# A change to a kernel

A Trainium2 kernel in Tile. Each change is traced through the code before it is run; then its result is given, and at the end why.

## The inputs

From the reference program:

~~~python
D_MODEL = 2048
BATCH = 1
SEQ = 512
DEPTH = 1
CHUNK = 64
Q_BLOCK = 128
D_MIX = D_MODEL
D_ATTN = D_MIX // 2
D_SSM = D_MIX - D_ATTN
N_HEADS = 8
DV = D_ATTN // N_HEADS
DK = DV // 2
SSM_CH = 16
SSM_GROUPS = D_SSM // SSM_CH
SSM_STATE = 64
D_FF = 5632
CONV_W = 3
PLE_DIM = 256
LN_EPS = 1e-5
NEG_INF = -1e30
DEEPNORM_ALPHA = (2.0 * DEPTH) ** 0.25
DEEPNORM_BETA = (8.0 * DEPTH) ** -0.25
D_IN = 2 * D_ATTN + 2 * D_ATTN + D_ATTN + D_SSM
kernel_name = "hybrid_diffattn_s5_convffn_deepnorm"
~~~

The reference program's inputs, by name, type and shape:

~~~text
x: float32 [1, 512, 2048]
p: float32 [1, 1, 512, 256]
ln_in_g: float32 [2048]
ln_in_b: float32 [2048]
w_in: float32 [1, 2048, 4096]
lambda_q1: float32 [1, 64]
lambda_k1: float32 [1, 64]
lambda_q2: float32 [1, 64]
lambda_k2: float32 [1, 64]
g_subln: float32 [1, 128]
a_re: float32 [1, 64, 64]
a_im: float32 [1, 64, 64]
log_dt: float32 [1, 64]
b_re: float32 [1, 64, 64, 16]
b_im: float32 [1, 64, 64, 16]
c_re: float32 [1, 64, 16, 64]
c_im: float32 [1, 64, 16, 64]
d_skip: float32 [1, 1024]
w_glu: float32 [1, 1024, 1024]
b_glu: float32 [1, 1024]
w_o: float32 [1, 2048, 2048]
ln1_g: float32 [1, 2048]
ln1_b: float32 [1, 2048]
w_up: float32 [1, 2048, 11264]
conv_w: float32 [1, 3, 11264]
conv_b: float32 [1, 11264]
w_down: float32 [1, 5632, 2048]
w_ple: float32 [1, 256, 2048]
w_pg: float32 [1, 2048, 2048]
b_pg: float32 [1, 2048]
ln2_g: float32 [1, 2048]
ln2_b: float32 [1, 2048]
~~~

## The kernel

This version passes the check below. Parts that the changes do not touch are left out, as marked.

~~~python
import math
from contextlib import ExitStack
import numpy as np
import concourse.bass as bass
import concourse.tile as tile
from concourse import mybir
F32 = mybir.dt.float32
F32R = mybir.dt.float32r
I32 = mybir.dt.int32
AF = mybir.ActivationFunctionType
ALU = mybir.AluOpType
AX = mybir.AxisListType
PSUM = bass.MemoryType.PSUM
DRAM = bass.MemoryType.DRAM
P = 128
S = 512
D = 2048
NK = D // P
NH = 8
# ... lines 20 to 23 left out
G = 64
NS = 64
C = 16
TS = 8
KC = S // TS
GB = 4
EPS = 1e-5
# ... lines 31 to 34 left out
class Kernel:
    def __init__(self, tc, a):
        self.tc, self.nc, self.a = tc, tc.nc, a
    def pool(self, stack, name, **kw):
        return stack.enter_context(self.tc.tile_pool(name=name, bufs=1, **kw))
    def ps(self, tag, name=None):
        return self.pp.tile([P, S], F32, name=name or tag, tag=tag, bufs=self.ps_bufs[tag])
    def split(self, H, L, src):
        self.nc.scalar.copy(out=H, in_=src)
        self.nc.vector.tensor_tensor(out=L, in0=src, in1=H.bitcast(F32), op=ALU.subtract)
    def piece(self, src):
        raw = self.wp.tile([P, 1024], F32, name="raw", tag="raw", bufs=4)
        self.nc.sync.dma_start(out=raw, in_=src)
        H = self.wp.tile([P, 1024], F32R, name="wh", tag="wh", bufs=3)
        L = self.wp.tile([P, 1024], F32R, name="wl", tag="wl", bufs=3)
        self.split(H, L, raw)
        return H, L
    def mm3(self, ps, sH, sL, mH, mL, start, stop):
        mm = self.nc.tensor.matmul
        mm(ps, lhsT=sH, rhs=mH, start=start, stop=False)
        mm(ps, lhsT=sH, rhs=mL, start=False, stop=False)
        mm(ps, lhsT=sL, rhs=mH, start=False, stop=stop)
    def chan_tile(self, srcs, X, nk=NK):
        ps = self.ps("mm")
        for hf in range(nk // 8):
            H, L = self.piece(srcs[hf])
            for kk in range(8):
                k = hf * 8 + kk
                s = slice(kk * P, kk * P + P)
                self.mm3(ps, H[:, s], L[:, s], X[:, 0, k], X[:, 1, k], k == 0, k == nk - 1)
        return ps
    def tok_chunk(self, srcs, X, ks, width=512):
        per = 1024 // width
        pss = [self.ps("mm") for _ in range(4)]
        n = len(ks)
        for i in range(0, n, per):
            H, L = self.piece(srcs[i // per])
            for kk in range(per):
                k = ks[i + kk]
                m = slice(kk * width, kk * width + width)
                for t in range(4):
                    s = slice(t * P, t * P + P)
                    self.mm3(pss[t][:, :width], X[:, 0, k, s], X[:, 1, k, s], H[:, m], L[:, m],
                             i + kk == 0, i + kk == n - 1)
        return pss
    def ln_rows(self, x, g, b):
        nc = self.nc
        st = self.small.tile([P, 4, 6], F32, name="lnst", tag="lnst", bufs=2)
        for c in range(4):
            nc.vector.bn_stats(out=st[:, c], in_=x[:, c * 512:(c + 1) * 512])
        mv = self.small.tile([P, 2], F32, name="lnmv", tag="lnmv", bufs=2)
        nc.vector.bn_aggr(out=mv, in_=st)
        rs = self.small.tile([P, 1], F32, name="lnrs", tag="lnrs", bufs=2)
        nc.gpsimd.tensor_scalar(out=rs, in0=mv[:, 1:2], scalar1=EPS, scalar2=None, op0=ALU.add)
        nc.gpsimd.tensor_tensor(out=rs, in0=rs, in1=self.mhalf, op=ALU.pow)
        nc.vector.scalar_tensor_tensor(out=x, in0=x, scalar=mv[:, 0:1], in1=g, op0=ALU.subtract, op1=ALU.mult)
        nc.vector.scalar_tensor_tensor(out=x, in0=x, scalar=rs, in1=b, op0=ALU.mult, op1=ALU.add)
    def to_T(self, x, t, X, nk=NK, tag="tr"):
        for j in range(0, nk, 4):
            n = min(4, nk - j)
            tr = self.ps(tag).rearrange("p (a b) -> p a b", b=P)
            for i in range(n):
                self.nc.tensor.transpose(tr[:, i], x[:, (j + i) * P:(j + i + 1) * P], self.ident)
            s = slice(t * P, t * P + P)
            self.split(X[:, 0, j:j + n, s], X[:, 1, j:j + n, s], tr[:, :n])
    def build(self):
        tc, nc, a = self.tc, self.nc, self.a
        with ExitStack() as es:
            cst = self.cst = self.pool(es, "cst")
            self.small = self.pool(es, "small")
            self.wp = self.pool(es, "wp")
            big = self.pool(es, "big")
            dr = self.pool(es, "dr", space=DRAM)
            self.T = big.tile([P, 2, NK, S], F32R, name="T")
            self.h_d = dr.tile([P, 4, D], F32, name="h_d")
            self.ple_d = dr.tile([4, 4, P, S], F32, name="ple_d")
            self.mix_d = dr.tile([NH, P, 2, S], F32R, name="mix_d")
            self.u_d = dr.tile([TS, C * G, KC], F32, name="u_d")
            self.x_d = dr.tile([P, G, KC], F32, name="x_d")
# ... lines 114 to 119 stand in the diff
            self.mhalf = cst.tile([P, 1], F32, name="mhalf")
            nc.gpsimd.memset(self.mhalf, -0.5)
            with ExitStack() as e1:
                self.pp = self.pool(e1, "pp0", space=PSUM)
                self.ps_bufs = {"mm": 4, "sc": 4}
# ... lines 125 to 136 stand in the diff
                with ExitStack() as e2:
                    self.acc = self.pool(e2, "accp", reuse_waits="tile").tile([P, 4, D], F32, name="acc")
                    self.out_proj()
                    self.ple_gate()
                    self.ffn()
    def start(self):
        nc, a = self.nc, self.a
        with ExitStack() as es:
            sp = self.pool(es, "start")
            h = sp.tile([P, 4, D], F32, name="h")
            g = sp.tile([P, D], F32, name="ling")
            b = sp.tile([P, D], F32, name="linb")
            p = sp.tile([P, 4, PLE], F32, name="p")
            pT = sp.tile([P, 2, PLE // P, S], F32R, name="pT")
# ... lines 151 to 156 left out
            for t in range(4):
                self.to_T(p[:, t], t, pT, nk=2, tag="sc")
            for c in range(4):
                pss = self.tok_chunk([a["w_ple"][c]], pT, range(2))
                for t in range(4):
                    o = sp.tile([P, S], F32, name="pleo", tag="pleo", bufs=3)
                    nc.scalar.copy(out=o, in_=pss[t])
                    nc.sync.dma_start(out=self.ple_d[c, t], in_=o)
            for t in range(4):
# ... lines 166 to 196 stand in the diff
        v.tensor_scalar(out=out, in0=out, scalar1=MAGIC, scalar2=None, op0=ALU.subtract)
    def exp_(self, out, x):
        v = self.nc.vector
        n, t, i = (self.tmp(j) for j in range(3))
        v.tensor_scalar(out=x, in0=x, scalar1=-87.0, scalar2=88.0, op0=ALU.max, op1=ALU.min)
# ... lines 202 to 210 stand in the diff
        v.tensor_scalar(out=ii, in0=ii, scalar1=23, scalar2=None, op0=ALU.logical_shift_left)
        v.scalar_tensor_tensor(out=out, in0=t, scalar=1.0, in1=i, op0=ALU.add, op1=ALU.mult)
    def sincos_(self, s_out, c_out, x):
        v = self.nc.vector
        n, m, z, s, c, e = (self.tmp(j) for j in range(6))
        self.round_(n, x, 2.0 / math.pi)
        for d in (1.5703125, 4.837512969970703125e-4, 7.54978995489188216e-8):
# ... lines 218 to 233 stand in the diff
        v.tensor_scalar(out=e, in0=e, scalar1=4.0, scalar2=None, op0=ALU.is_equal)
        v.tensor_tensor(out=A, in0=A, in1=e, op=ALU.subtract)
# ... lines 236 to 241 stand in the diff
        v.tensor_tensor(out=c_out, in0=A, in1=c, op=ALU.mult)
        v.tensor_tensor(out=e, in0=B, in1=s, op=ALU.mult)
        v.tensor_tensor(out=c_out, in0=c_out, in1=e, op=ALU.subtract)
    def tmp(self, j):
        return self.tmps[:, j]
    def ssm_tables(self):
        nc, a, v, q = self.nc, self.a, self.nc.vector, self.nc.gpsimd
        t = self.tab
        par = t.tile([P, 3, G], F32, name="par")
        nc.sync.dma_start(out=par[:, 0], in_=a["log_dt"].partition_broadcast(P))
        nc.sync.dma_start(out=par[:, 1:3], in_=a["a"])
        sgn = self.sgn = t.tile([P, 1], F32, name="sgn")
        nc.vector.memset(sgn[0:NS], -1.0)
        nc.vector.memset(sgn[NS:P], 1.0)
        Pr = self.Pr = t.tile([P, TS + 1, G], F32, name="Pr")
        Pi = self.Pi = t.tile([P, TS + 1, G], F32, name="Pi")
# ... lines 258 to 264 stand in the diff
        self.tmps = sp.tile([P, 8, G], F32, name="tmps")
# ... lines 266 to 276 stand in the diff
        den, e, f = self.tmp(0), self.tmp(1), self.tmp(2)
        v.tensor_tensor(out=den, in0=ar, in1=ar, op=ALU.mult)
# ... lines 279 to 284 stand in the diff
        v.tensor_tensor(out=e, in0=nr, in1=ar, op=ALU.mult)
        v.tensor_tensor(out=f, in0=li, in1=ai, op=ALU.mult)
        v.tensor_tensor(out=e, in0=e, in1=f, op=ALU.add)
        v.tensor_tensor(out=cr, in0=e, in1=den, op=ALU.mult)
        v.tensor_tensor(out=e, in0=li, in1=ar, op=ALU.mult)
# ... lines 290 to 295 stand in the diff
        def cmul(orr, oi, ar_, ai_, br_, bi_, n):
            t1, t2 = x[:, 0, :n], x[:, 1, :n]
            q.tensor_tensor(out=t1, in0=ar_, in1=br_, op=ALU.mult)
            q.tensor_tensor(out=t2, in0=ai_, in1=bi_, op=ALU.mult)
            q.tensor_tensor(out=orr, in0=t1, in1=t2, op=ALU.subtract)
            q.tensor_tensor(out=t1, in0=ar_, in1=bi_, op=ALU.mult)
            q.tensor_tensor(out=t2, in0=ai_, in1=br_, op=ALU.mult)
            q.tensor_tensor(out=oi, in0=t1, in1=t2, op=ALU.add)
        n = 1
        while n < TS:
# ... lines 306 to 314 stand in the diff
                v.tensor_copy(out=self.l8[r, 0, k], in_=Pr[r, TS, gs])
                v.tensor_scalar(out=self.l8[r, 1, k], in0=Pi[r, TS, gs], scalar1=2.0 * k - 1.0, scalar2=None, op0=ALU.mult)
        q.tensor_scalar(out=Qi, in0=Qi, scalar1=sgn, scalar2=None, op0=ALU.mult)
        msgn = self.tmps[:, 3, 0:1]
# ... lines 319 to 372 stand in the diff
        XS = sp.tile([P, 2, G // 2, KC + 1], F32, name="XS")
        for gh in range(2):
            for ri in range(2):
                nc.sync.dma_start(out=XS[gh * NS:gh * NS + NS, ri, :, 1:], in_=self.x_d[ri * NS:ri * NS + NS, gh * 32:gh * 32 + 32])
# ... lines 377 to 382 stand in the diff
            for r in range(2):
# ... lines 384 to 420 stand in the diff
        nc.sync.dma_start(out=gsl, in_=a["g_subln"])
        nc.vector.tensor_scalar(out=gsl, in0=gsl, scalar1=1.0 - LAM_INIT, scalar2=None, op0=ALU.mult)
        lv = ap.tile([P, 4, 64], F32, name="lv")
        for i in range(4):
            nc.sync.dma_start(out=lv[:, i], in_=a["lams"][i].partition_broadcast(P))
        le = ap.tile([P, 4], F32, name="le")
        for i in range(2):
            nc.vector.tensor_tensor(out=lv[:, i], in0=lv[:, i], in1=lv[:, 2 + i], op=ALU.mult)
            nc.vector.reduce_sum(out=le[:, i:i + 1], in_=lv[:, i], axis=AX.X)
        nc.scalar.activation(out=le[:, 0:2], in_=le[:, 0:2], func=AF.Exp)
        nc.vector.tensor_tensor(out=le[:, 2:3], in0=le[:, 1:2], in1=le[:, 0:1], op=ALU.subtract)
# ... lines 432 to 529 stand in the diff
            gp = self.pool(es, "ln1", reuse_waits="tile")
            g = gp.tile([P, D], F32, name="ln1g")
            b = gp.tile([P, D], F32, name="ln1b")
# ... lines 533 to 535 left out
            for c in range(4):
                pss = self.tok_chunk(a["w_o"][c], self.T, range(NK))
                cs = slice(c * 512, c * 512 + 512)
                for t in range(4):
                    nc.vector.scalar_tensor_tensor(out=acc[:, t, cs], in0=acc[:, t, cs], scalar=ALPHA, in1=pss[t], op0=ALU.mult, op1=ALU.add)
            for t in range(4):
                self.ln_rows(acc[:, t], g, b)
                self.to_T(acc[:, t], t, self.T, tag="mm")
    def ple_gate(self):
        nc, a, acc = self.nc, self.a, self.acc
        with ExitStack() as es:
            gp = self.pool(es, "pg", reuse_waits="tile")
            bp = gp.tile([P, D], F32, name="bpg")
            nc.sync.dma_start(out=bp, in_=a["b_pg"].partition_broadcast(P))
            for c in range(4):
                pss = self.tok_chunk(a["w_pg"][c], self.T, range(NK))
                cs = slice(c * 512, c * 512 + 512)
                for t in range(4):
                    pl = gp.tile([P, S], F32, name="pl", tag="pl", bufs=4)
                    nc.sync.dma_start(out=pl, in_=self.ple_d[c, t])
                    sg = gp.tile([P, S], F32, name="sgp", tag="sgp", bufs=3)
                    nc.vector.tensor_tensor(out=sg, in0=pss[t], in1=bp[:, cs], op=ALU.add)
                    nc.scalar.activation(out=sg, in_=sg, func=AF.Sigmoid)
                    nc.gpsimd.tensor_tensor(out=sg, in0=sg, in1=pl, op=ALU.mult)
                    nc.vector.scalar_tensor_tensor(out=acc[:, t, cs], in0=acc[:, t, cs], scalar=ALPHA, in1=sg, op0=ALU.mult, op1=ALU.add)
    def ffn(self):
        nc, a, acc = self.nc, self.a, self.acc
        with ExitStack() as es:
            fp = self.pool(es, "ffn", reuse_waits="tile")
            cw = fp.tile([P, 4, 2 * NFT], F32, name="cw")
            nc.sync.dma_start(out=cw, in_=a["conv"])
            F = fp.tile([P, 2, max(FBLK), S], F32R, name="F")
            j0 = 0
            for nb in FBLK:
                for j in range(nb):
                    c = []
                    for w in range(2):
                        jj = j0 + j + NFT * w
                        ps = self.chan_tile(a["w_up"][jj], self.T)
# ... lines 575 to 582 left out
                for c in range(4):
                    pss = self.tok_chunk([a["w_down"][(j0 + k) // 2, c] for k in range(0, nb, 2)], F, range(nb))
                    cs = slice(c * 512, c * 512 + 512)
# ... lines 586 to 588 left out
        with ExitStack() as es:
            gp = self.pool(es, "ln2", reuse_waits="tile")
# ... lines 591 to 597 left out
def _chan(w):
    K, N = w.shape
    return w.reshape(K // 1024, 8, P, N // P, P).transpose(3, 0, 2, 1, 4).reshape(N // P, K // 1024, P, 1024)
def _tok(w, width=512):
    K, N = w.shape
    per = 1024 // width
    return w.reshape(K // P // per, per, P, N // width, width).transpose(3, 0, 2, 1, 4).reshape(N // width, K // P // per, P, 1024)
def prepare(x):
# ... lines 606 to 633 left out
    bc = np.stack([np.concatenate(z) for z in ((br, bi), (bi, br), (cr, ci), (ci, cr))], 1)
# ... lines 635 to 653 left out
~~~

## The check

Each version is built for the chip and then run in the instruction-level simulator with its race detector on. The run must end, and the outputs must be finite and agree with the reference within bounds. A version can fail by a data race, a semaphore race, a deadlock, NaN or inf, wrong values, a read of memory that it has not written, or a refusal by the build. The simulator fills memory that was never written with NaN and refuses most reads of bytes that still belong to an earlier tile. Tile gives a tile its slot at its first write; tiles of one tag take their slots in the order in which the code first writes them, while other ready work may be reordered; a deadlock over slots is found when the kernel is built. The race detector takes semaphore waits and drains, with what follows from them, as order. Queue order serves between TensorE's matmuls and transposes, except in the row-tile case below; on another engine it does not order a compute instruction's write after an earlier compute instruction's read, whatever the distance. It also counts as data races, when nothing orders them, two engines on one PSUM bank and 32-partition quadrant, reads included; two matmuls from different row tiles of one tiling mode into one bank and quadrant; and two Pool instructions in which different Q7 cores both read or both write the same 16 partitions, the cores being counted from each operand's start partition. A wait on an engine's compute instruction covers its earlier compute instructions. Most reads of SBUF or PSUM bytes last written under another tensor's name are refused, padding included.

## Change 1, to the kernel above

~~~diff
--- before.py
+++ after.py
@@ -114,6 +114,7 @@
             self.s_d = dr.tile([P, 2, G // 2, KC + 1], F32, name="s_d")
             self.cp_d = dr.tile([P, G, TS * C], F32, name="cp_d")
             self.m_d = dr.tile([TS, C, G, TS * C], F32, name="m_d")
+            self.bt_d = dr.tile([P, G, P], F32, name="bt_d")
             self.y_d = dr.tile([TS, C * G, KC], F32, name="y_d")
             self.ident = cst.tile([P, P], F32, name="ident")
             nc.sync.dma_start(out=self.ident, in_=a["ident"])
@@ -125,12 +126,9 @@
                 self.start()
             with ExitStack() as e1:
                 self.pp = self.pool(e1, "ppA", space=PSUM, reuse_waits="tile")
-                self.ps_bufs = {"mm": 2, "sc": 3, "tr": 3}
-                self.project_u()
-                with ExitStack() as e2:
-                    bg = self.background()
-                    self.attention(e2, bg)
-                    self.glu()
+                self.ps_bufs = {"mm": 2, "sc": 2, "tr": 4}
+                with ExitStack() as e2, tc.manual_schedule():
+                    self.mixer(e2)
             with ExitStack() as e1:
                 self.pp = self.pool(e1, "ppC", space=PSUM, reuse_waits="tile")
                 self.ps_bufs = {"mm": 8}
@@ -166,31 +164,98 @@
                 self.ln_rows(h[:, t], g, b)
                 nc.sync.dma_start(out=self.h_d[:, t], in_=h[:, t])
                 self.to_T(h[:, t], t, self.T, tag="sc")
-    def project_u(self):
-        nc, a = self.nc, self.a
-        with ExitStack() as es:
-            up = self.pool(es, "up", reuse_waits="tile")
-            for k in range(8):
-                ps = self.chan_tile(a["w_u"][k], self.T)
-                o = up.tile([P, TS, KC], F32, name="uo", tag="uo", bufs=2)
-                nc.scalar.copy(out=o, in_=ps.rearrange("p (k s) -> p s k", s=TS))
-                nc.sync.dma_start(out=self.u_d[:, k * P:(k + 1) * P].rearrange("s p k -> p s k"), in_=o)
+    def side(self, gen, delay=0):
+        self.sides.append([self.slot + delay, gen])
+    def tick(self):
+        for x in list(self.sides):
+            if x[0] <= self.slot:
+                try:
+                    x[0] = self.slot + (next(x[1]) or 1)
+                except StopIteration:
+                    self.sides.remove(x)
+        self.slot += 1
+    def fetch(self, i, splits):
+        q = self.queue
+        while self.n_dma < min(len(q), i + 5):
+            raw = self.wp.tile([P, 1024], F32, name="raw", tag="raw", bufs=4)
+            self.nc.sync.dma_start(out=raw, in_=q[self.n_dma])
+            self.raws.append(raw)
+            self.n_dma += 1
+        while splits and self.n_split < min(len(q), i + splits):
+            H = self.wp.tile([P, 1024], F32R, name="wh", tag="wh", bufs=3)
+            L = self.wp.tile([P, 1024], F32R, name="wl", tag="wl", bufs=3)
+            self.split(H, L, self.raws.pop(0))
+            self.parts.append((H, L))
+            self.n_split += 1
+    def slot_tile(self, X, nk=NK):
+        ps = None
+        for hf in range(nk // 8):
+            i = self.n_used
+            for c in range(2):
+                self.fetch(i, 2 + c)
+                self.tick()
+                if ps is None:
+                    ps = self.ps("mm")
+                H, L = self.parts[0]
+                for kk in range(4 * c, 4 * c + 4):
+                    k = hf * 8 + kk
+                    s = slice(kk * P, kk * P + P)
+                    self.mm3(ps, H[:, s], L[:, s], X[:, 0, k], X[:, 1, k], k == 0, k == nk - 1)
+            self.parts.pop(0)
+            self.n_used += 1
+        return ps
+    def mixer(self, es):
+        nc, a, T = self.nc, self.a, self.T
+        self.sides, self.slot = [], 0
+        self.raws, self.parts = [], []
+        self.n_dma = self.n_split = self.n_used = 0
+        self.queue = [a["w_u"][k][i] for k in range(8) for i in range(2)]
+        self.queue += [a["w_" + n][h][i] for h in range(NH) for n in "kqv" for i in range(2)]
+        self.queue += [a["w_glu"][k][0] for k in range(8)]
+        self.u_done = self.y_done = False
+        with self.tc.using_default_side("right"):
+            self.ap = self.pool(es, "attn", reuse_waits="tile")
+        self.side(self.background())
+        for k in range(8):
+            ps = self.slot_tile(T)
+            self.side(self.put_u(k, ps))
+        self.attention()
+        self.glu()
+        while self.sides:
+            self.tick()
+        self.gp.release()
+    def put_u(self, k, ps):
+        nc = self.nc
+        o = self.ap.tile([P, TS, KC], F32, name="uo", tag="vT", bufs=2)
+        nc.scalar.copy(out=o, in_=ps.rearrange("p (k s) -> p s k", s=TS))
+        yield 1
+        nc.sync.dma_start(out=self.u_d[:, k * P:(k + 1) * P].rearrange("s p k -> p s k"), in_=o)
+        self.u_done = k == 7
     def background(self):
         with ExitStack() as es:
             self.tab = self.pool(es, "tab", reuse_waits="tile")
             with ExitStack() as e1:
+                self.sp = self.pool(e1, "ssm0", reuse_waits="tile")
+                yield from self.ssm_tables()
+            with ExitStack() as e1:
                 self.sp = self.pool(e1, "ssm1", reuse_waits="tile")
-                self.ssm_tables()
-                yield
-                yield from self.ssm_in()
+                yield from self.ssm_kernels()
+            while not self.u_done:
+                yield 1
+            yield 2
             with ExitStack() as e1:
                 self.sp = self.pool(e1, "ssm2", reuse_waits="tile")
+                yield from self.ssm_in()
+                yield 2
+            with ExitStack() as e1:
+                self.sp = self.pool(e1, "ssm2b", reuse_waits="tile")
                 yield from self.ssm_scan()
             with ExitStack() as e1:
                 self.sp = self.pool(e1, "ssm3", reuse_waits="tile")
                 yield from self.ssm_out()
         self.gp = self.tc.alloc_tile_pool(name="glu", bufs=1, reuse_waits="tile")
         yield from self.gelu()
+        self.y_done = True
     def round_(self, out, x, scale):
         v = self.nc.vector
         v.tensor_scalar(out=out, in0=x, scalar1=scale, scalar2=MAGIC, op0=ALU.mult, op1=ALU.add)
@@ -202,9 +267,11 @@
         self.round_(n, x, 1.4426950408889634)
         v.scalar_tensor_tensor(out=x, in0=n, scalar=-0.693359375, in1=x, op0=ALU.mult, op1=ALU.add)
         v.scalar_tensor_tensor(out=x, in0=n, scalar=2.12194440e-4, in1=x, op0=ALU.mult, op1=ALU.add)
+        yield
         v.tensor_scalar(out=t, in0=x, scalar1=1.0 / 5040, scalar2=None, op0=ALU.mult)
         for c in (1.0 / 720, 1.0 / 120, 1.0 / 24, 1.0 / 6, 0.5, 1.0):
             v.scalar_tensor_tensor(out=t, in0=t, scalar=c, in1=x, op0=ALU.add, op1=ALU.mult)
+        yield
         ii = i.bitcast(I32)
         v.tensor_scalar(out=n, in0=n, scalar1=127.0, scalar2=None, op0=ALU.add)
         v.tensor_copy(out=ii, in_=n)
@@ -218,16 +285,19 @@
             v.scalar_tensor_tensor(out=x, in0=n, scalar=-d, in1=x, op0=ALU.mult, op1=ALU.add)
         self.round_(m, n, 0.25)
         v.scalar_tensor_tensor(out=m, in0=m, scalar=-4.0, in1=n, op0=ALU.mult, op1=ALU.add)
+        yield
         v.tensor_tensor(out=z, in0=x, in1=x, op=ALU.mult)
         v.tensor_scalar(out=s, in0=z, scalar1=-1.9515295891e-4, scalar2=8.3321608736e-3, op0=ALU.mult, op1=ALU.add)
         v.tensor_tensor(out=s, in0=s, in1=z, op=ALU.mult)
         v.scalar_tensor_tensor(out=s, in0=s, scalar=-1.6666654611e-1, in1=z, op0=ALU.add, op1=ALU.mult)
         v.scalar_tensor_tensor(out=s, in0=s, scalar=1.0, in1=x, op0=ALU.add, op1=ALU.mult)
+        yield
         v.tensor_scalar(out=c, in0=z, scalar1=2.443315711809948e-5, scalar2=-1.388731625493765e-3, op0=ALU.mult, op1=ALU.add)
         v.tensor_tensor(out=c, in0=c, in1=z, op=ALU.mult)
         v.scalar_tensor_tensor(out=c, in0=c, scalar=4.166664568298827e-2, in1=z, op0=ALU.add, op1=ALU.mult)
         v.scalar_tensor_tensor(out=c, in0=c, scalar=-0.5, in1=z, op0=ALU.add, op1=ALU.mult)
         v.tensor_scalar(out=c, in0=c, scalar1=1.0, scalar2=None, op0=ALU.add)
+        yield
         A, B = z, n
         v.tensor_tensor(out=e, in0=m, in1=m, op=ALU.mult)
         v.tensor_scalar(out=A, in0=e, scalar1=0.0, scalar2=None, op0=ALU.is_equal)
@@ -236,6 +306,7 @@
         v.tensor_scalar(out=B, in0=m, scalar1=1.0, scalar2=None, op0=ALU.is_equal)
         v.tensor_scalar(out=e, in0=m, scalar1=-1.0, scalar2=None, op0=ALU.is_equal)
         v.tensor_tensor(out=B, in0=B, in1=e, op=ALU.subtract)
+        yield
         v.tensor_tensor(out=s_out, in0=A, in1=s, op=ALU.mult)
         v.tensor_tensor(out=e, in0=B, in1=c, op=ALU.mult)
         v.tensor_tensor(out=s_out, in0=s_out, in1=e, op=ALU.add)
@@ -258,7 +329,6 @@
         Qr = self.Qr = t.tile([P, TS, G], F32, name="Qr")
         Qi = self.Qi = t.tile([P, TS, G], F32, name="Qi")
         self.l8 = t.tile([P, 2, 2, G // 2], F32, name="l8")
-        self.idn = t.tile([C, C], F32, name="idn")
         self.dsk = t.tile([C, G], F32, name="dsk")
         nc.sync.dma_start(out=self.dsk, in_=a["d_skip"])
         sp = self.sp
@@ -266,11 +336,12 @@
         w = sp.tile([P, 6, G], F32, name="w")
         dt, ar, ai = w[:, 0], par[:, 1], par[:, 2]
         mag, th, sn, cs = w[:, 1], w[:, 2], w[:, 3], w[:, 4]
-        self.exp_(dt, par[:, 0])
+        yield 2
+        yield from self.exp_(dt, par[:, 0])
         v.tensor_tensor(out=th, in0=dt, in1=ar, op=ALU.mult)
-        self.exp_(mag, th)
+        yield from self.exp_(mag, th)
         v.tensor_tensor(out=th, in0=dt, in1=ai, op=ALU.mult)
-        self.sincos_(sn, cs, th)
+        yield from self.sincos_(sn, cs, th)
         lr, li = Pr[:, 1], Pi[:, 1]
         v.tensor_tensor(out=lr, in0=mag, in1=cs, op=ALU.mult)
         v.tensor_tensor(out=li, in0=mag, in1=sn, op=ALU.mult)
@@ -279,6 +350,7 @@
         v.tensor_tensor(out=e, in0=ai, in1=ai, op=ALU.mult)
         v.tensor_tensor(out=den, in0=den, in1=e, op=ALU.add)
         v.reciprocal(out=den, in_=den)
+        yield
         nr = w[:, 5]
         v.tensor_scalar(out=nr, in0=lr, scalar1=1.0, scalar2=None, op0=ALU.subtract)
         cr, ci = Qr[:, TS - 1], Qi[:, TS - 1]
@@ -290,6 +362,7 @@
         v.tensor_tensor(out=f, in0=nr, in1=ai, op=ALU.mult)
         v.tensor_tensor(out=e, in0=e, in1=f, op=ALU.subtract)
         v.tensor_tensor(out=ci, in0=e, in1=den, op=ALU.mult)
+        yield
         nc.gpsimd.memset(Pr[:, 0], 1.0)
         nc.gpsimd.memset(Pi[:, 0], 0.0)
         x = sp.tile([P, 2, 4, G], F32, name="x4")
@@ -306,9 +379,12 @@
             bc = [z[:, n:n + 1].to_broadcast([P, n, G]) for z in (Pr, Pi)]
             cmul(Pr[:, n + 1:2 * n + 1], Pi[:, n + 1:2 * n + 1], Pr[:, 1:n + 1], Pi[:, 1:n + 1], bc[0], bc[1], n)
             n *= 2
+            yield
         for s in range(TS - 2, -1, -1):
             j = slice(TS - 1 - s, TS - s)
             cmul(Qr[:, s:s + 1], Qi[:, s:s + 1], Pr[:, j], Pi[:, j], Qr[:, TS - 1:TS], Qi[:, TS - 1:TS], 1)
+            if s % 2:
+                yield
         for gh in range(2):
             r, gs = slice(gh * NS, gh * NS + NS), slice(gh * 32, gh * 32 + 32)
             for k in range(2):
@@ -319,54 +395,74 @@
         v.tensor_scalar(out=msgn, in0=sgn, scalar1=-1.0, scalar2=None, op0=ALU.mult)
         q.tensor_scalar(out=Pr, in0=Pr, scalar1=msgn, scalar2=None, op0=ALU.mult)
         q.tensor_scalar(out=Pi, in0=Pi, scalar1=-1.0, scalar2=None, op0=ALU.mult)
+    def ssm_kernels(self):
+        Kp = self.sp.tile([C, 2, GB, 2 * TS - 1, C], F32, name="Kp")
+        self.nc.vector.memset(Kp, 0.0)
+        live = []
+        for b in range(G // GB):
+            live.append(self.ssm_batch(b, Kp[:, b % 2], self.nc.gpsimd if b % 2 else self.nc.vector))
+            for _ in range(2):
+                yield
+                live = [x for x in live if next(x, "end") != "end"]
+        while live:
+            yield
+            live = [x for x in live if next(x, "end") != "end"]
+    def ssm_batch(self, b, K, q):
+        nc, a, sp = self.nc, self.a, self.sp
+        e = "v" if q is nc.vector else "g"
+        gs = slice(b * GB, b * GB + GB)
+        bx = sp.tile([P, 4, GB, C], F32, name="bx", tag="bx", bufs=2)
+        nc.sync.dma_start(out=bx, in_=a["bc"][b])
+        yield
+        Bp = sp.tile([P, GB, TS, C], F32, name="Bp", tag="Bp" + e, bufs=1)
+        Cp = sp.tile([P, GB, TS + 1, C], F32, name="Cp", tag="Cp" + e, bufs=1)
+        t = sp.tile([P, GB, TS + 1, C], F32, name="t", tag="t" + e, bufs=1)
+        for out, n, r, i, k in ((Bp, TS, self.Qr, self.Qi, 0), (Cp, TS + 1, self.Pr, self.Pi, 2)):
+            tr, ti = (z[:, :, gs].rearrange("p s g -> p g s").unsqueeze(3).to_broadcast([P, GB, n, C]) for z in (r, i))
+            x1, x2 = (bx[:, k + j].unsqueeze(2).to_broadcast([P, GB, n, C]) for j in range(2))
+            q.tensor_tensor(out=out, in0=tr, in1=x1, op=ALU.mult)
+            q.tensor_tensor(out=t[:, :, :n], in0=ti, in1=x2, op=ALU.mult)
+            q.tensor_tensor(out=out, in0=out, in1=t[:, :, :n], op=ALU.add)
+            yield
+        yield
+        nc.sync.dma_start(out=self.cp_d[:, gs], in_=Cp[:, :, 1:].rearrange("p g t c -> p g (t c)"))
+        tr = self.ps("tr").rearrange("p (a b) -> p a b", b=P)
+        for g in range(GB):
+            nc.tensor.transpose(tr[:, g], Bp[:, g].rearrange("p s c -> p (s c)"), self.ident)
+        kp = self.ps("sc").rearrange("p (a b) -> p a b", b=P)
+        for g in range(GB):
+            nc.tensor.matmul(kp[:C, g], lhsT=Bp[:, g, TS - 1], rhs=Cp[:, g, :TS].rearrange("p t c -> p (t c)"), start=True, stop=True)
+        BT = sp.tile([P, GB, P], F32, name="BT", tag="BT", bufs=1)
+        nc.scalar.copy(out=BT, in_=tr)
+        nc.scalar.copy(out=K[:, :, TS - 1:].rearrange("p g t c -> p g (t c)"), in_=kp[:C])
+        for g in range(GB):
+            k0 = K[:, g, TS - 1]
+            nc.vector.scalar_tensor_tensor(out=k0, in0=self.ident[:C, :C], scalar=self.dsk[:, b * GB + g:b * GB + g + 1], in1=k0, op0=ALU.mult, op1=ALU.add)
+        yield
+        nc.sync.dma_start(out=self.bt_d[:, gs], in_=BT)
+        for s in range(TS):
+            nc.sync.dma_start(out=self.m_d[s][:, gs], in_=K[:, :, TS - 1 - s:2 * TS - 1 - s].rearrange("p g t c -> p g (t c)"))
     def ssm_in(self):
-        nc, a, q = self.nc, self.a, self.nc.gpsimd
-        sp = self.sp
-        Kp = sp.tile([C, 2, GB, 2 * TS - 1, C], F32, name="Kp")
-        nc.gpsimd.memset(Kp, 0.0)
-        for b in range(G // GB):
-            gs = slice(b * GB, b * GB + GB)
-            bx = sp.tile([P, 4, GB, C], F32, name="bx", tag="bx", bufs=2)
-            nc.sync.dma_start(out=bx, in_=a["bc"][b])
-            u = sp.tile([P, GB, KC], F32, name="u", tag="u", bufs=2)
-            nc.sync.dma_start(out=u, in_=self.u_d.rearrange("s (c g) k -> (s c) g k", c=C)[:, gs])
-            Bp = sp.tile([P, GB, TS, C], F32, name="Bp", tag="Bp", bufs=1)
-            Cp = sp.tile([P, GB, TS + 1, C], F32, name="Cp", tag="Cp", bufs=1)
-            t = sp.tile([P, GB, TS + 1, C], F32, name="t", tag="t", bufs=1)
-            def build(out, n, r, i, k):
-                def tb(z):
-                    return z[:, :, gs].rearrange("p s g -> p g s").unsqueeze(3).to_broadcast([P, GB, n, C])
-                def xb(z):
-                    return z.unsqueeze(2).to_broadcast([P, GB, n, C])
-                q.tensor_tensor(out=out, in0=tb(r), in1=xb(bx[:, k]), op=ALU.mult)
-                q.tensor_tensor(out=t[:, :, :n], in0=tb(i), in1=xb(bx[:, k + 1]), op=ALU.mult)
-                q.tensor_tensor(out=out, in0=out, in1=t[:, :, :n], op=ALU.add)
-            build(Bp, TS, self.Qr, self.Qi, 0)
-            build(Cp, TS + 1, self.Pr, self.Pi, 2)
-            nc.sync.dma_start(out=self.cp_d[:, gs], in_=Cp[:, :, 1:].rearrange("p g t c -> p g (t c)"))
-            tr = self.ps("tr").rearrange("p (a b) -> p a b", b=P)
-            for g in range(GB):
-                nc.tensor.transpose(tr[:, g], Bp[:, g].rearrange("p s c -> p (s c)"), self.ident)
-            BT = sp.tile([P, GB, P], F32, name="BT", tag="BT", bufs=1)
-            nc.scalar.copy(out=BT, in_=tr)
-            kp = self.ps("sc").rearrange("p (a b) -> p a b", b=P)
-            for g in range(GB):
-                nc.tensor.matmul(kp[:C, g], lhsT=Bp[:, g, TS - 1], rhs=Cp[:, g, :TS].rearrange("p t c -> p (t c)"), start=True, stop=True)
-            K = Kp[:, b % 2]
-            nc.scalar.copy(out=K[:, :, TS - 1:].rearrange("p g t c -> p g (t c)"), in_=kp[:C])
-            for g in range(GB):
-                k0 = K[:, g, TS - 1]
-                nc.vector.scalar_tensor_tensor(out=k0, in0=self.ident[:C, :C], scalar=self.dsk[:, b * GB + g:b * GB + g + 1], in1=k0, op0=ALU.mult, op1=ALU.add)
-            for s in range(TS):
-                nc.sync.dma_start(out=self.m_d[s][:, gs], in_=K[:, :, TS - 1 - s:2 * TS - 1 - s].rearrange("p g t c -> p g (t c)"))
-            xp = self.ps("sc").rearrange("p (a b) -> p a b", b=KC)
-            for g in range(GB):
-                nc.tensor.matmul(xp[:, g], lhsT=BT[:, g], rhs=u[:, g], start=True, stop=True)
-            xo = sp.tile([P, GB, KC], F32, name="xo", tag="xo", bufs=2)
-            nc.scalar.copy(out=xo, in_=xp[:, :GB])
-            nc.sync.dma_start(out=self.x_d[:, gs], in_=xo)
-            if b % 2:
+        nc, sp = self.nc, self.sp
+        ld = []
+        for b in range(G // 8 + 2):
+            if b < G // 8:
+                gs = slice(b * 8, b * 8 + 8)
+                BT = sp.tile([P, 8, P], F32, name="BT2", tag="BT2", bufs=2)
+                nc.sync.dma_start(out=BT, in_=self.bt_d[:, gs])
+                u = sp.tile([P, 8, KC], F32, name="u", tag="u", bufs=2)
+                nc.sync.dma_start(out=u, in_=self.u_d.rearrange("s (c g) k -> (s c) g k", c=C)[:, gs])
+                ld.append((gs, BT, u))
+            yield
+            if b >= 1 and ld:
+                gs, BT, u = ld.pop(0)
+                xp = self.ps("tr").rearrange("p (a b) -> p a b", b=KC)
+                for g in range(8):
+                    nc.tensor.matmul(xp[:, g], lhsT=BT[:, g], rhs=u[:, g], start=True, stop=True)
+                xo = sp.tile([P, 8, KC], F32, name="xo", tag="xo", bufs=2)
+                nc.scalar.copy(out=xo, in_=xp)
                 yield
+                nc.sync.dma_start(out=self.x_d[:, gs], in_=xo)
     def ssm_scan(self):
         nc, q = self.nc, self.nc.gpsimd
         sp = self.sp
@@ -377,6 +473,7 @@
         q.memset(XS[:, :, :, 0:1], 0.0)
         ta = sp.tile([P, 2, G // 2], F32, name="ta")
         tb = sp.tile([P, 2, G // 2], F32, name="tb")
+        yield 4
         for k in range(1, KC):
             x0, x1 = XS[:, :, :, k], XS[:, :, :, k + 1]
             q.tensor_tensor(out=ta, in0=x0, in1=self.l8[:, 0], op=ALU.mult)
@@ -384,37 +481,43 @@
                 q.tensor_tensor(out=tb[:, r], in0=XS[:, 1 - r, :, k], in1=self.l8[:, 1, r], op=ALU.mult)
             q.tensor_tensor(out=ta, in0=ta, in1=tb, op=ALU.add)
             q.tensor_tensor(out=x1, in0=x1, in1=ta, op=ALU.add)
-            if k % 6 == 0:
+            if k % 2 == 0:
                 yield
+        yield
         nc.sync.dma_start(out=self.s_d, in_=XS)
+        yield 3
     def ssm_out(self):
         nc, sp = self.nc, self.sp
-        for b in range(G // 8):
-            gs = slice(b * 8, b * 8 + 8)
-            gh, hs = b // 4, slice((b % 4) * 8, (b % 4) * 8 + 8)
-            M = sp.tile([P, 8, P], F32, name="M", tag="M", bufs=2)
-            nc.sync.dma_start(out=M, in_=self.m_d.rearrange("s c g x -> (s c) g x")[:, gs])
-            Cq = sp.tile([P, 8, P], F32, name="Cq", tag="Cq", bufs=2)
-            nc.sync.dma_start(out=Cq, in_=self.cp_d[:, gs])
-            u = sp.tile([P, 8, KC], F32, name="u2", tag="u2", bufs=2)
-            nc.sync.dma_start(out=u, in_=self.u_d.rearrange("s (c g) k -> (s c) g k", c=C)[:, gs])
-            sv = sp.tile([P, 8, KC], F32, name="sv", tag="sv", bufs=2)
-            for ri in range(2):
-                nc.sync.dma_start(out=sv[ri * NS:ri * NS + NS], in_=self.s_d[gh * NS:gh * NS + NS, ri, hs, 0:KC])
-            yp = self.ps("sc").rearrange("p (a b) -> p a b", b=KC)
-            for g in range(8):
-                nc.tensor.matmul(yp[:, g], lhsT=M[:, g], rhs=u[:, g], start=True, stop=False)
-                nc.tensor.matmul(yp[:, g], lhsT=Cq[:, g], rhs=sv[:, g], start=False, stop=True)
-            yo = sp.tile([P, 8, KC], F32, name="yo", tag="yo", bufs=2)
-            nc.scalar.copy(out=yo, in_=yp)
-            nc.sync.dma_start(out=self.y_d.rearrange("t (c g) k -> (t c) g k", c=C)[:, gs], in_=yo)
-            if b % 2:
+        ld = []
+        for b in range(G // 8 + 1):
+            if b < G // 8:
+                gs = slice(b * 8, b * 8 + 8)
+                gh, hs = b // 4, slice((b % 4) * 8, (b % 4) * 8 + 8)
+                M = sp.tile([P, 8, P], F32, name="M", tag="M", bufs=2)
+                nc.sync.dma_start(out=M, in_=self.m_d.rearrange("s c g x -> (s c) g x")[:, gs])
+                Cq = sp.tile([P, 8, P], F32, name="Cq", tag="Cq", bufs=2)
+                nc.sync.dma_start(out=Cq, in_=self.cp_d[:, gs])
+                u = sp.tile([P, 8, KC], F32, name="u2", tag="u2", bufs=2)
+                nc.sync.dma_start(out=u, in_=self.u_d.rearrange("s (c g) k -> (s c) g k", c=C)[:, gs])
+                sv = sp.tile([P, 8, KC], F32, name="sv", tag="sv", bufs=2)
+                for ri in range(2):
+                    nc.sync.dma_start(out=sv[ri * NS:ri * NS + NS], in_=self.s_d[gh * NS:gh * NS + NS, ri, hs, 0:KC])
+                ld.append((gs, M, Cq, u, sv))
+            yield
+            if b >= 1 and ld:
+                gs, M, Cq, u, sv = ld.pop(0)
+                yp = self.ps("tr").rearrange("p (a b) -> p a b", b=KC)
+                for g in range(8):
+                    nc.tensor.matmul(yp[:, g], lhsT=M[:, g], rhs=u[:, g], start=True, stop=False)
+                    nc.tensor.matmul(yp[:, g], lhsT=Cq[:, g], rhs=sv[:, g], start=False, stop=True)
+                yo = sp.tile([P, 8, KC], F32, name="yo", tag="yo", bufs=2)
+                nc.scalar.copy(out=yo, in_=yp)
                 yield
-    def attention(self, es, bg):
-        nc, a = self.nc, self.a
+                nc.sync.dma_start(out=self.y_d.rearrange("t (c g) k -> (t c) g k", c=C)[:, gs], in_=yo)
+        yield 3
+    def attention(self):
+        nc, a, ap = self.nc, self.a, self.ap
         T = self.T
-        with self.tc.using_default_side("right"):
-            ap = self.pool(es, "attn", reuse_waits="tile")
         Dm = ap.tile([P, S], F32, name="Dm")
         nc.sync.dma_start(out=Dm, in_=a["dist"])
         gsl = ap.tile([P, 1], F32, name="gsl")
@@ -432,98 +535,122 @@
         nlam = le[:, 3:4]
         nc.vector.tensor_scalar(out=nlam, in0=le[:, 2:3], scalar1=LAM_INIT, scalar2=None, op0=ALU.subtract)
         for h in range(NH):
+            Dh = ap.tile([P, S], F32, name="Dh", tag="Dh", bufs=2)
+            nc.gpsimd.tensor_scalar(out=Dh, in0=Dm, scalar1=-8.0 * 2.0 ** -(h + 1), scalar2=None, op0=ALU.mult)
             qk = []
-            for nm in ("q", "k"):
-                ps = self.chan_tile(a["w_" + nm][h], T)
+            for nm in "kq":
+                ps = self.slot_tile(T)
                 z = ap.tile([P, 2, S], F32R, name=nm + "T", tag=nm + "T", bufs=2)
                 self.split(z[:, 0], z[:, 1], ps)
                 qk.append(z)
-                next(bg, None)
-            ps = self.chan_tile(a["w_v"][h], T)
-            vT = ap.tile([P, S], F32, name="vT", tag="vT", bufs=1)
-            nc.scalar.copy(out=vT, in_=ps)
-            tr = self.ps("tr").rearrange("p (a b) -> p a b", b=P)
-            for t in range(4):
-                nc.tensor.transpose(tr[:, t], vT[:, t * P:(t + 1) * P], self.ident)
             V = ap.tile([P, 2, 4, P], F32R, name="V", tag="V", bufs=2)
-            self.split(V[:, 0], V[:, 1], tr)
-            next(bg, None)
-            Dh = ap.tile([P, S], F32, name="Dh", tag="Dh", bufs=2)
-            nc.gpsimd.tensor_scalar(out=Dh, in0=Dm, scalar1=-8.0 * 2.0 ** -(h + 1), scalar2=None, op0=ALU.mult)
-            ho = ap.tile([P, 2, 4, P], F32R, name="ho", tag="ho", bufs=1)
-            for ii in ((3, 0), (2, 1)):
-                self.attend(ap, Dh, gsl, nlam, qk[0], qk[1], V, ii, ho)
-                next(bg, None)
+            last = h == NH - 1
+            ho = T[:, :, h].rearrange("p a (t q) -> p a t q", q=P) if last else ap.tile([P, 2, 4, P], F32R, name="ho", tag="ho", bufs=1)
+            left = [4]
+            for x, i in enumerate((3, 0, 2, 1)):
+                self.side(self.attend(ap, Dh, gsl, nlam, qk[1], qk[0], V, h, i, ho, left), 1 + (2 if last else 3) * x)
+            ps = self.slot_tile(T)
+            self.side(self.put_v(ap, V, ps))
+    def put_v(self, ap, V, ps):
+        nc = self.nc
+        vT = ap.tile([P, S], F32, name="vT", tag="vT", bufs=2)
+        nc.scalar.copy(out=vT, in_=ps)
+        yield 1
+        tr = self.ps("tr").rearrange("p (a b) -> p a b", b=P)
+        for t in range(4):
+            nc.tensor.transpose(tr[:, t], vT[:, t * P:(t + 1) * P], self.ident)
+        yield 1
+        self.split(V[:, 0], V[:, 1], tr)
+    def attend(self, ap, Dh, gsl, nlam, qT, kT, V, h, i, ho, left):
+        nc = self.nc
+        n = P * (i + 1)
+        qs = slice(i * P, i * P + P)
+        sm = self.small.tile([P, 8], F32, name="sm", tag="sm", bufs=6)
+        nmx, den, rms = sm[:, 0:2], sm[:, 2:4], sm[:, 4:5]
+        pss = []
+        for m in range(2):
+            r = slice(64 * m, 64 * m + 64)
+            ps = self.ps("sc")
+            self.mm3(ps[:, :n], qT[r, 0, qs], qT[r, 1, qs], kT[r, 0, :n], kT[r, 1, :n], True, True)
+            pss.append(ps)
+        yield 1
+        E = ap.tile([P, 2, S], F32, name="E", tag="E", bufs=3)
+        for m in range(2):
+            nc.vector.tensor_tensor_reduce(out=E[:, m, :n], in0=pss[m][:, :n], in1=Dh[:, S - n:], scale=-0.125, scalar=3e38,
+                                           op0=ALU.add, op1=ALU.min, accum_out=nmx[:, m:m + 1])
+        for m in range(2):
+            nc.scalar.activation(out=E[:, m, :n], in_=E[:, m, :n], func=AF.Exp, scale=-1.0, bias=nmx[:, m:m + 1], accum_out=den[:, m:m + 1])
+        yield 1
+        nc.vector.reciprocal(out=den, in_=den)
+        nc.vector.tensor_scalar(out=den[:, 1:2], in0=den[:, 1:2], scalar1=nlam, scalar2=None, op0=ALU.mult)
+        nc.scalar.activation(out=E[:, 1, :n], in_=E[:, 1, :n], func=AF.Copy, scale=den[:, 1:2])
+        nc.vector.scalar_tensor_tensor(out=E[:, 0, :n], in0=E[:, 0, :n], scalar=den[:, 0:1], in1=E[:, 1, :n], op0=ALU.mult, op1=ALU.add)
+        yield 2
+        tr = self.ps("tr").rearrange("p (a b) -> p a b", b=P)
+        for k in range(i + 1):
+            nc.tensor.transpose(tr[:, k], E[:, 0, k * P:(k + 1) * P], self.ident)
+        yield 1
+        aT = ap.tile([P, 2, 4, P], F32R, name="aT", tag="aT", bufs=2)
+        self.split(aT[:, 0, :i + 1], aT[:, 1, :i + 1], tr[:, :i + 1])
+        yield 2
+        o = self.ps("tr")[:, :P]
+        for k in range(i + 1):
+            self.mm3(o, aT[:, 0, k], aT[:, 1, k], V[:, 0, k], V[:, 1, k], k == 0, k == i)
+        yield 1
+        on = ap.tile([P, P], F32, name="on", tag="on", bufs=2)
+        nc.scalar.activation(out=on, in_=o, func=AF.Square, accum_out=rms)
+        nc.vector.tensor_scalar(out=rms, in0=rms, scalar1=1.0 / P, scalar2=EPS, op0=ALU.mult, op1=ALU.add)
+        nc.gpsimd.tensor_tensor(out=rms, in0=rms, in1=self.mhalf, op=ALU.pow)
+        yield 1
+        nc.scalar.activation(out=on, in_=o, func=AF.Copy, scale=rms)
+        yield 1
+        tr = self.ps("tr")[:, :P]
+        nc.tensor.transpose(tr, on, self.ident)
+        yield 1
+        nc.scalar.activation(out=ho[:, 0, i], in_=tr, func=AF.Copy, scale=gsl)
+        nc.vector.scalar_tensor_tensor(out=ho[:, 1, i], in0=tr, scalar=gsl, in1=ho[:, 0, i].bitcast(F32), op0=ALU.mult, op1=ALU.subtract)
+        left[0] -= 1
+        if not left[0] and h < NH - 1:
+            yield 1
             nc.gpsimd.dma_start(out=self.mix_d[h], in_=ho.rearrange("p a t q -> p a (t q)"))
-    def attend(self, ap, Dh, gsl, nlam, qT, kT, V, ii, ho):
-        nc = self.nc
-        sm = self.small.tile([P, 20], F32, name="sm", tag="sm", bufs=4)
-        nmx, den, rcp, sq, rms = sm[:, 0:4], sm[:, 4:8], sm[:, 8:12], sm[:, 12:14], sm[:, 14:16]
-        E = ap.tile([P, 2, 5 * P], F32, name="E", tag="E", bufs=3)
-        off = (0, P * (ii[0] + 1))
-        e = [[E[:, m, off[x]:off[x] + P * (ii[x] + 1)] for m in range(2)] for x in range(2)]
-        for x, i in enumerate(ii):
-            n = P * (i + 1)
-            qs = slice(i * P, i * P + P)
-            for m in range(2):
-                r = slice(64 * m, 64 * m + 64)
-                c = 2 * m + x
-                ps = self.ps("sc")
-                self.mm3(ps[:, :n], qT[r, 0, qs], qT[r, 1, qs], kT[r, 0, :n], kT[r, 1, :n], True, True)
-                nc.vector.tensor_tensor_reduce(out=e[x][m], in0=ps[:, :n], in1=Dh[:, S - n:], scale=-0.125, scalar=3e38,
-                                               op0=ALU.add, op1=ALU.min, accum_out=nmx[:, c:c + 1])
-                nc.scalar.activation(out=e[x][m], in_=e[x][m], func=AF.Exp, scale=-1.0, bias=nmx[:, c:c + 1], accum_out=den[:, c:c + 1])
-        nc.vector.reciprocal(out=rcp, in_=den)
-        nc.vector.tensor_scalar(out=rcp[:, 2:4], in0=rcp[:, 2:4], scalar1=nlam, scalar2=None, op0=ALU.mult)
-        ops = self.ps("tr").rearrange("p (a b) -> p a b", b=P)
-        on = ap.tile([P, 2, P], F32, name="on", tag="on", bufs=2)
-        for x, i in enumerate(ii):
-            nc.scalar.activation(out=e[x][1], in_=e[x][1], func=AF.Copy, scale=rcp[:, 2 + x:3 + x])
-            nc.vector.scalar_tensor_tensor(out=e[x][0], in0=e[x][0], scalar=rcp[:, x:x + 1], in1=e[x][1], op0=ALU.mult, op1=ALU.add)
-            tr = self.ps("tr").rearrange("p (a b) -> p a b", b=P)
-            for k in range(i + 1):
-                nc.tensor.transpose(tr[:, k], e[x][0][:, k * P:(k + 1) * P], self.ident)
-            aT = ap.tile([P, 2, 4, P], F32R, name="aT", tag="aT", bufs=2)
-            self.split(aT[:, 0, :i + 1], aT[:, 1, :i + 1], tr[:, :i + 1])
-            for k in range(i + 1):
-                self.mm3(ops[:, x], aT[:, 0, k], aT[:, 1, k], V[:, 0, k], V[:, 1, k], k == 0, k == i)
-            nc.scalar.activation(out=on[:, x], in_=ops[:, x], func=AF.Square, accum_out=sq[:, x:x + 1])
-        nc.vector.tensor_scalar(out=rms, in0=sq, scalar1=1.0 / P, scalar2=EPS, op0=ALU.mult, op1=ALU.add)
-        nc.gpsimd.tensor_tensor(out=rms, in0=rms, in1=self.mhalf.to_broadcast([P, 2]), op=ALU.pow)
-        tr = self.ps("tr").rearrange("p (a b) -> p a b", b=P)
-        for x in range(2):
-            nc.scalar.activation(out=on[:, x], in_=ops[:, x], func=AF.Copy, scale=rms[:, x:x + 1])
-            nc.tensor.transpose(tr[:, x], on[:, x], self.ident)
-        for x, i in enumerate(ii):
-            nc.scalar.activation(out=ho[:, 0, i], in_=tr[:, x], func=AF.Copy, scale=gsl)
-            nc.vector.scalar_tensor_tensor(out=ho[:, 1, i], in0=tr[:, x], scalar=gsl, in1=ho[:, 0, i].bitcast(F32), op0=ALU.mult, op1=ALU.subtract)
     def gelu(self):
         nc, gp = self.nc, self.gp
         self.bg_ = gp.tile([P, 8], F32, name="bg")
         nc.sync.dma_start(out=self.bg_, in_=self.a["b_glu"])
+        yield 2
+        nc.vector.tensor_scalar(out=self.bg_, in0=self.bg_, scalar1=-1.0, scalar2=None, op0=ALU.mult)
         Y = self.Y = gp.tile([P, 2, 8, S], F32R, name="Y")
         for k in range(8):
             y0 = gp.tile([P, TS, KC], F32, name="y0", tag="y0", bufs=2)
             nc.sync.dma_start(out=y0, in_=self.y_d[:, k * P:(k + 1) * P].rearrange("t p k -> p t k"))
+            yield 2
             y1 = gp.tile([P, S], F32, name="y1", tag="sg", bufs=2)
             nc.scalar.activation(out=y1, in_=y0.rearrange("p t k -> p k t"), func=AF.Gelu_apprx_tanh)
             self.split(Y[:, 0, k], Y[:, 1, k], y1)
-            if k % 4 == 3:
-                yield
     def glu(self):
-        nc, a, gp = self.nc, self.a, self.gp
-        T, Y = self.T, self.Y
-        for h in range(NH):
-            nc.gpsimd.dma_start(out=T[:, :, h], in_=self.mix_d[h])
+        nc, a = self.nc, self.a
+        T = self.T
+        for h in range(NH - 1):
+            self.side(self.get_mix(h), 2 * h)
+        while not self.y_done:
+            self.tick()
         for k in range(8):
-            ps = self.chan_tile(a["w_glu"][k], Y, nk=8)
-            sg = gp.tile([P, S], F32, name="sg", tag="sg", bufs=2)
-            y1 = gp.tile([P, S], F32, name="y1", tag="y0", bufs=2)
-            nc.scalar.activation(out=sg, in_=ps, func=AF.Sigmoid, bias=self.bg_[:, k:k + 1])
-            nc.gpsimd.tensor_tensor(out=y1, in0=Y[:, 0, k].bitcast(F32), in1=Y[:, 1, k].bitcast(F32), op=ALU.add)
-            nc.vector.tensor_tensor(out=sg, in0=y1, in1=sg, op=ALU.mult)
-            self.split(T[:, 0, 8 + k], T[:, 1, 8 + k], sg)
-        gp.release()
+            ps = self.slot_tile(self.Y, nk=8)
+            self.side(self.gate(k, ps))
+    def get_mix(self, h):
+        self.nc.gpsimd.dma_start(out=self.T[:, :, h], in_=self.mix_d[h])
+        yield
+    def gate(self, k, ps):
+        nc, gp, T, Y = self.nc, self.gp, self.T, self.Y
+        sg = gp.tile([P, S], F32, name="sg", tag="sg", bufs=2)
+        y1 = gp.tile([P, S], F32, name="y1", tag="y0", bufs=2)
+        nc.scalar.activation(out=sg, in_=ps, func=AF.Exp, scale=-1.0, bias=self.bg_[:, k:k + 1])
+        nc.gpsimd.tensor_tensor(out=y1, in0=Y[:, 0, k].bitcast(F32), in1=Y[:, 1, k].bitcast(F32), op=ALU.add)
+        nc.vector.tensor_scalar(out=sg, in0=sg, scalar1=1.0, scalar2=None, op0=ALU.add)
+        nc.vector.reciprocal(out=sg, in_=sg)
+        nc.vector.tensor_tensor(out=sg, in0=y1, in1=sg, op=ALU.mult)
+        self.split(T[:, 0, 8 + k], T[:, 1, 8 + k], sg)
+        yield
     def out_proj(self):
         nc, a, acc = self.nc, self.a, self.acc
         with ExitStack() as es:
~~~

### Trace

1. The diff in its order.
   - A DRAM tile `bt_d` is added. PSUM tags become mm 2, sc 2, tr 4 (8 banks), and the mixer is traced under `tc.manual_schedule()`.
   - `project_u` becomes `put_u` (tag vT). `side`, `tick`, `fetch` and `slot_tile` interleave generators with weight tiles (raw 4, wh/wl 3).
   - `background` is split into pools ssm0, ssm1, ssm2, ssm2b, ssm3. `exp_`, `sincos_` and `ssm_tables` gain yields, and `idn` goes.
   - `ssm_kernels`/`ssm_batch` write `cp_d`, `bt_d`, `m_d`, with per-engine tags Bp, Cp, t. `ssm_in` and `ssm_out` load groups of 8 one step ahead and use tag tr.
   - `attend` takes one query block with delays, and `put_v` is new. `gelu`, `get_mix` and `gate` become sides, and the sigmoid becomes Exp, add, reciprocal.

2. Does `fetch` keep within its slots? At i = 2 and later, `fetch(i-1, 3)` has left n_split = i+2, so DMAs up to i+5 leave 3 raws pending, within 4. wh/wl hold pieces i, i+1, i+2, which is 3 of 3, and piece i-1's matmuls are already traced. The first call differs: `while self.n_dma < min(len(q), i + 5)` with i = 0 traces five raw DMAs before any split, on 4 slots. With order kept per engine, only the sync queue waits at the fifth, while ACT and DVE split raw 0 and free its slot. That start is harmless if order is per engine, and stuck if one global order is kept. The printed lines do not decide between the two.

3. `ssm_batch` slots. The advances are: 1 bx, 2 Bp, 3 Cp, 4 idle, 5 PE and copies, 6 DMAs. The next batch on the same engine is four advances later, so its Bp write meets advance 6, after the last Bp and Cp readers at 5. BT is written at 5 and read at 6; the next BT comes at the equivalent of 7. Kp halves are read at 6 and rewritten at 9. bx is read until 3 and its slot is rewritten at 5. These close.

4. DRAM reads. `bt_d` is written for all 64 groups by advance 6 of batch 15, before `ssm_in` reads it. `u_done` becomes true after the eighth u DMA is traced. `s_d`, `x_d` and `y_d` are written in trace before their reads. The memory side closes.

5. Attention tags at head spacing 12 slots. With start s, `attend` acts at s (sc), s+1 (E), s+2, s+4 (transposes to tr), s+5 (split), s+7 (o to tr), s+8, s+9 (last read of o), s+10 (transpose to tr), s+11 (ho). E spans s+1..s+4, aT s+5..s+7, on s+8..s+10: at most two each at spacing 3. sm needs up to 5 of 6. For ho with one buffer, the last write is at s0+21, its DMA at s0+22, and the next head's first write at s0+24. V is written at s0+6 and first read at s0+8. The q/k order agrees: the queue has "kqv" and the call passes `qk[1], qk[0]`. All of these close.

6. Do four tr banks suffice? The u tiles take ticks 0..31. Head 0 has k and q in 32..39, so s0 = 40; head 1 has s0 = 52. Starts for head 0 are 41, 44, 47, 50; head 1's first is 53. Tiles written at tick 57:
   - head 1, x=0: 53+4 = 57, transposes of E, read at 58 by `split`.
   - head 0, x=3: 50+7 = 57, o, read at 58 and 59.
   - head 0, x=2: 47+10 = 57, transpose of on, read at 58 by the ho writes.
   - head 1 `put_v`: vT at 56, transposes at 57, split at 58.

   Four tr tiles are live when tick 58 opens, and every bank is taken.

7. Does another tr tile arrive first at tick 58? `self.side(self.background())` is the first entry of `sides`, so it runs before all attends and `put_v`. Its clock:
   - Slot 0, then `yield 2` to 2. The first `exp_` occupies 2, 3, 4, the second 4, 5, 6, and `sincos_` 6..10 with four yields.
   - The reciprocal's yield leads to 11 and the one after ci to 12. n = 1, 2, 4 run at 12, 13, 14; the Q loop yields after s = 5, 3, 1, from 15, 16, 17. The tables end at 18.
   - `ssm_kernels` starts at 18, and batch b is first advanced at 19+2b. Its PE stage is at 23+2b, thus odd ticks 23..53; batch 15 ends at 54.
   - `u_done` was set at 33 (tile 7 copied at 32, DMA at 33), so only `yield 2` follows, to 56.
   - `ssm_in`: b=0 loads at 56. At 57 its `if b >= 1` fails and b=1 loads. At 58 `xp = self.ps("tr")` and eight matmuls are traced, then `nc.scalar.copy(out=xo, in_=xp)`.

   Thus xp is the fifth tr tile, traced before any reader at 58 of the four.

8. Can the fifth simply wait? The xp matmul on PE needs a bank. The E-transpose tile is released after `self.split(aT...)`, whose `scalar.copy` stands behind the xo copy on ACT. The on-transpose tile is released after the ho activation on ACT, also behind it. `put_v`'s tile needs its `scalar.copy`, behind it as well. The o tile needs the Square at 58 and the Copy at 59 on ACT, again behind it. The xo copy waits for xp. The Trainium skill's PSUM page states that the ScalarE queue is strict FIFO, so with the traced order kept the cycle is PE xp → bank → ACT reader → ACT xo copy → xp. Only a scheduler that moved the readers ahead of the xo copy would escape, and `manual_schedule` in the diff points to the written order.

9. Earlier background uses of tr, for contrast. At tick 51 the o tile of 48 has been read at 50 and this tick's attend tiles come later in the list. At 49 two are live, and at 53 only one. Tick 58 is the first full house.

10. Remaining places. Space: ssm3 needs about 28 KiB, ssm1 about 25 KiB, and attn shrinks because E drops from 15 to 12 KiB while vT gains 2. `gate` computes 1/(1+exp(-x-b)) with `bg_` negated first, so its value agrees with the sigmoid. `idn` has no printed reader. The new Vector broadcasts are SBUF operands starting at partition 0.

11. Weighing. No race or value fault was found. The tr shortage at tick 58 follows from fixed counts on every schedule that keeps the written order, and the raw start in step 2 could only end the same way. The forecast is a slot deadlock found at build. The doubt is how strictly `manual_schedule` keeps order.

Verdict before the run: it deadlocks (chance of passing: 13 in 100).

### Result

The version deadlocked.

~~~text
DeadlockException: Deadlock detected!
Tile sc_1894 (needed by I-1895, InstMatmult from kernel.py::434) is waiting for a slot of tag 'sc' (without tag= or offset=, a tile's tag is its name) of pool 'ppA' (bufs=2); all of that tag's slots are held by sc_1861, sc_1865.
Tile Bp_1949 (needed by I-1952, InstTensorTensor from kernel.py::423) is waiting for a slot of tag 'Bpg' of pool 'ssm1' (bufs=1); all of that tag's slots are held by Bp_1775.
If the tiles on a line above must be live at the same time, raise bufs= for their tag or give some of them another tag.
  line 777, in kernel: with tile.TileContext(nc) as tc:
~~~

## Trying a fix

The first line names `sc_1894`, needed by a matmul, with both `sc` banks held by `sc_1861` and `sc_1865`. Tick 44 starts head 0's second `attend` and fills both; their readers run at tick 45. The background side comes first, and batch 11's PE stage falls on 23+22 = 45, so `kp` is traced before those readers. DVE then holds the `k0` updates, which need `kp`, ahead of `tensor_tensor_reduce`: a cycle. `Bp_1949`, tag `Bpg`, is likely batch 13 waiting for batch 11's `Bp_1775`. The split into delayed sides set this off; tick 51 repeats it, and `xp` meets four full `tr` banks at 58. Reversing the order would fail at 47. A repair needs a bank free at every background turn: `mm` holds one tile there, so `kp`, `xp` and `yp` belong in it.

~~~diff
--- before.py
+++ after.py
@@ -430,5 +430,5 @@
         for g in range(GB):
             nc.tensor.transpose(tr[:, g], Bp[:, g].rearrange("p s c -> p (s c)"), self.ident)
-        kp = self.ps("sc").rearrange("p (a b) -> p a b", b=P)
+        kp = self.ps("mm").rearrange("p (a b) -> p a b", b=P)
         for g in range(GB):
             nc.tensor.matmul(kp[:C, g], lhsT=Bp[:, g, TS - 1], rhs=Cp[:, g, :TS].rearrange("p t c -> p (t c)"), start=True, stop=True)
@@ -457,5 +457,5 @@
             if b >= 1 and ld:
                 gs, BT, u = ld.pop(0)
-                xp = self.ps("tr").rearrange("p (a b) -> p a b", b=KC)
+                xp = self.ps("mm").rearrange("p (a b) -> p a b", b=KC)
                 for g in range(8):
                     nc.tensor.matmul(xp[:, g], lhsT=BT[:, g], rhs=u[:, g], start=True, stop=True)
@@ -507,5 +507,5 @@
             if b >= 1 and ld:
                 gs, M, Cq, u, sv = ld.pop(0)
-                yp = self.ps("tr").rearrange("p (a b) -> p a b", b=KC)
+                yp = self.ps("mm").rearrange("p (a b) -> p a b", b=KC)
                 for g in range(8):
                     nc.tensor.matmul(yp[:, g], lhsT=M[:, g], rhs=u[:, g], start=True, stop=False)
~~~

`slot_tile` takes its bank after the first tick, when the previous tile's reader is traced, so a background turn sees at most one live `mm` tile. Each moved tile is copied in its own turn, making two of two. Attends alone then need two `sc` and four `tr` banks; Bp's transposes find at most two `tr` tiles live. The PSUM total stays eight. What remains is a hidden fault in SBUF space, a race or a value later in the mixer. Chance of passing: 82 in 100.

The patched version passed the check.

The run confirms that the `sc` cycle is gone and that the check finds no other fault; the patched version was not run on a chip. Two counts of the try need correction. The attends alone hold at most three `tr` banks, and the fourth is that of `put_v`. With the order reversed, the same shortage of `sc` would come first at tick 41, where batch 9's PE stage meets head 0's first `attend`, and not only at 47. The patch cures the fault for the check and keeps every delay and side. It gives up a spare `mm` bank: a later weight tile can wait for a background copy. Moving `xp` and `yp` was not tested alone, so the shortage at tick 58 stays a count. `ssm_batch`'s transposes still share `tr`.

## Why change 1 failed

The rule comes from the code and the message: under `manual_schedule` without `engines=`, as here, each engine keeps the written order. A tile must therefore not be requested while the last reader of the slot it needs is still to be traced behind work on that reader's own engine that itself needs the new tile.

In the passing kernel `sc` had three slots, and each score tile was read right after its matmuls, before the background was advanced.

On a chip. The build stops while the instructions are being ordered, so no program exists and nothing reaches a chip.

The trace in hindsight. The forecast deadlock came, but from another tag and an earlier tick than the trace gave. Step 8 has the right kind of mechanism, while the reported shortage is of `sc` at tick 45, not of `tr` at tick 58. Step 5 lists the `sc` tiles of `attend` but never counts them against `kp`, so its "All of these close" does not hold for `sc`, and step 3 leaves `kp` out as well. Step 5's five `sm` tiles are one too many: each is live from s+1 to s+9, so the peak is four, which changes nothing. Step 11 holds in "a slot deadlock found at build", but its ground is not what is met first. The clock of steps 6 and 7 recounts and also places the reported fault. By that count tick 58 is a second shortage, which no run showed alone; the patched version moves `xp` out of `tr`. The first result settles that `manual_schedule`, as called here, holds the written order per engine, and the pass of the patched version settles that the five raw DMAs of step 2 do not stop the build.

To carry over. When generators are interleaved under a fixed written order and a tile's reader is moved to a later tick, count every tag, in PSUM or SBUF, that two generators share. Check at each tick whether a new tile is requested before the readers that free its slots are traced, above all when that tile's own readers stand ahead of them on the same engine.
